# A change to a kernel

A Trainium2 kernel in Tile. Each change is traced through the code before it is run; then its result is given, and at the end why.

## The inputs

From the reference program:

~~~python
D_MODEL = 2048
BATCH = 1
SEQ = 256
DEPTH = 2
N_A_LAYERS = DEPTH // 2
N_B_LAYERS = DEPTH - N_A_LAYERS
NORM_EPS = 1e-6
RWKV_HEAD_SIZE = 64
RWKV_HEADS = D_MODEL // RWKV_HEAD_SIZE
DECAY_LORA = 96
AAA_LORA = 96
MV_LORA = 64
GN_EPS = 64e-5
NSA_HEADS = 16
NSA_GROUPS = 4
NSA_REP = NSA_HEADS // NSA_GROUPS
NSA_HEAD_DIM = D_MODEL // NSA_HEADS
NSA_WIDTH = NSA_HEADS * NSA_HEAD_DIM
KV_WIDTH = NSA_GROUPS * NSA_HEAD_DIM
N_BRANCH = 3
CMP_BLOCK = 32
CMP_STRIDE = 16
CMP_HIDDEN = 256
SEL_BLOCK = 64
SEL_TOP_N = 16
WINDOW = 512
Q_BLOCK = 64
ROPE_DIM = NSA_HEAD_DIM // 4
ROPE_THETA = 500000.0
NEG_INF = -1e30
FORCE_BONUS = 1e4
kernel_name = 'hybrid_rwkv7_nsa_yoco'
_drawn_inputs = setup_inputs
def setup_inputs(seed: int = 0) -> dict:
    key = jax.random.key(seed)
    ks = jax.random.split(key, 32)
    D = D_MODEL
    na, nb = N_A_LAYERS, N_B_LAYERS
    nv = max(na - 1, 0)
    nrm = lambda i, shape, s: jax.random.normal(ks[i], shape, jnp.float32) * s
    return {
        'x': nrm(0, (BATCH, SEQ, D), 1.0),
        'a_norm_g': 1.0 + nrm(1, (na, D), 0.02),
        'a_mu': jax.random.uniform(ks[2], (na, 6, D), jnp.float32),
        'a_w_rkvz': nrm(3, (na, 4, D, D), D ** -0.5),
        'a_w0': jax.random.uniform(ks[4], (na, D), jnp.float32, minval=-6.0, maxval=0.0),
        'a_w1': nrm(5, (na, D, DECAY_LORA), D ** -0.5),
        'a_w2': nrm(6, (na, DECAY_LORA, D), 0.1 * DECAY_LORA ** -0.5),
        'a_a0': nrm(7, (na, D), 0.1),
        'a_a1': nrm(8, (na, D, AAA_LORA), D ** -0.5),
        'a_a2': nrm(9, (na, AAA_LORA, D), 0.1 * AAA_LORA ** -0.5),
        'a_v0': nrm(10, (nv, D), 0.1),
        'a_v1': nrm(11, (nv, D, MV_LORA), D ** -0.5),
        'a_v2': nrm(12, (nv, MV_LORA, D), 0.1 * MV_LORA ** -0.5),
        'a_k_k': 0.85 + nrm(13, (na, D), 0.02),
        'a_k_a': 1.0 + nrm(14, (na, D), 0.02),
        'a_r_k': nrm(15, (na, RWKV_HEADS, RWKV_HEAD_SIZE), 0.1),
        'a_ln_g': 1.0 + nrm(16, (na, D), 0.02),
        'a_ln_b': nrm(17, (na, D), 0.02),
        'a_w_o': nrm(18, (na, D, D), D ** -0.5),
        'kv_norm_g': 1.0 + nrm(19, (D,), 0.02),
        'kv_w': nrm(20, (D, 6 * KV_WIDTH), D ** -0.5),
        'cmp_pe': nrm(21, (2, CMP_BLOCK, NSA_HEAD_DIM), 0.1),
        'cmp_w1': nrm(22, (2, CMP_BLOCK * NSA_HEAD_DIM, CMP_HIDDEN), (CMP_BLOCK * NSA_HEAD_DIM) ** -0.5),
        'cmp_w2': nrm(23, (2, CMP_HIDDEN, NSA_HEAD_DIM), CMP_HIDDEN ** -0.5),
        'b_norm_g': 1.0 + nrm(24, (nb, D), 0.02),
        'b_w_in': nrm(25, (nb, D, 2 * NSA_WIDTH + N_BRANCH * NSA_HEADS), D ** -0.5),
        'b_gate_b': nrm(26, (nb, N_BRANCH * NSA_HEADS), 0.1),
        'b_w_o': nrm(27, (nb, NSA_WIDTH, D), NSA_WIDTH ** -0.5),
        'final_g': 1.0 + nrm(28, (D,), 0.02),
    }
def setup_inputs(seed=0):
    import zlib
    import numpy as np
    out = dict(_drawn_inputs(seed))
    spreads = {}
    factors = {'a_norm_g': 2.949,
     'a_w1': 8.0,
     'a_w2': 8.0,
     'a_a0': 2.905,
     'a_a1': 3.117,
     'a_a2': 3.094,
     'a_k_k': 8.0,
     'a_k_a': 5.961,
     'a_ln_g': 6.762,
     'a_ln_b': 6.572,
     'kv_norm_g': 8.0,
     'cmp_pe': 3.892,
     'b_norm_g': 8.0,
     'b_gate_b': 8.0,
     'final_g': 2.738}
    for name, (base, spread) in spreads.items():
        noise = np.random.default_rng([zlib.crc32(name.encode()), seed]).standard_normal(out[name].shape)
        drawn = base * np.exp(spread * noise) if base else spread * noise
        out[name] = jnp.asarray(drawn.astype(out[name].dtype))
    for name, factor in factors.items():
        out[name] = (out[name] * factor).astype(out[name].dtype)
    return out
~~~

## The kernel

This version passes the check below. Parts that the changes do not touch are left out, as marked.

~~~python
import math
from contextlib import ExitStack
import numpy as np
import concourse.bass as bass
import concourse.tile as tile
from concourse import mybir
from concourse._compat import with_exitstack
F32 = mybir.dt.float32
F32R = mybir.dt.float32r
AF = mybir.ActivationFunctionType
OP = mybir.AluOpType
AX = mybir.AxisListType
PSUM = bass.MemoryType.PSUM
T, D, NK = 256, 2048, 16
LORA = 96
CH = 64
NCH = T // CH
DECAY = math.exp(-0.5)
NEG = -1e30
NCMP = 15
GRP = 4
HEADS = 16
HID = 256
SCALE = 128 ** -0.5
# ... lines 25 to 43 left out
    tt = np.arange(2)[None] * 128 + p[:, None]
# ... lines 45 to 56 left out
RAWB, AHEAD, SPLB = 5, 3, 2
# ... lines 58 to 73 left out
WARM, PRE, KM, MEN = (11, 5, 4, 4), 4, 4, "vsgp"
QTB, QB, PB, TB, OGB, RPB = 1, 8, 3, 3, 1, 1
# ... lines 76 to 88 left out
    def add(self, gen):
        self.bg.append([gen, self.t, None])
# ... lines 91 to 124 left out
class Weights:
# ... lines 126 to 133 left out
    def add(self, ap, per, queue=True):
        n, cols = ap.shape[1:]
        self.pieces.append((ap, per))
        p = len(self.pieces) - 1
        units = [(p, u) for u in range(n // per)]
        if queue:
            self.queue(units)
        return units
# ... lines 142 to 146 left out
    def load(self, n):
        while self.loaded < min(n, len(self.loads)):
            p = self.loads[self.loaded]
            ap, per = self.pieces[p]
            n_, cols = ap.shape[1:]
            t = self.pool.tile([128, 1024], F32, name="wraw", bufs=self.raw_bufs)
            v = t[:, :n_ * cols].rearrange("p (k c) -> p k c", k=n_)
            self.nc.sync.dma_start(v, ap)
            self.raw[p] = [v, n_ // per]
            self.loaded += 1
    def get(self):
        self.ensure(self.taken + self.ahead + 1)
        self.taken += 1
        return self.hl.pop(0)
    def low(self, n=99):
        while self.due and n:
            n -= 1
            lv, src, hv, eng = self.due.pop(0)
            eng.tensor_tensor(lv, src, hv.bitcast(F32), op=OP.subtract)
    def ensure(self, n):
        while self.split < min(n, len(self.order)):
            p, u = self.order[self.split]
            if not self.hold:
                self.low()
            self.load(self.loads.index(p) + self.raw_bufs)
            ap, per = self.pieces[p]
            cols = ap.shape[2]
            src = self.raw[p][0][:, u * per:(u + 1) * per, :]
            pool, bufs = (self.pool, self.ahead + 2) if self.split < self.kept_from else (self.kept_pool, 8)
            hv, lv = [pool.tile([128, 512], F32R, name=nm, bufs=bufs)[:, :per * cols]
                      .rearrange("p (k c) -> p k c", k=per) for nm in ("whi", "wlo")]
            eng = self.nc.gpsimd if self.split in self.on_pool else self.nc.vector
            self.nc.scalar.activation(hv, src, AF.Copy)
            self.due.append((lv, src, hv, eng))
            if not (self.late or self.hold):
                self.low()
            self.hl.append((hv, lv))
            self.raw[p][1] -= 1
            if self.raw[p][1] == 0:
                del self.raw[p]
            self.split += 1
@with_exitstack
def hybrid_kernel(ctx: ExitStack, tc: tile.TileContext, a: dict, out: bass.AP):
    nc = tc.nc
    V, S, G, PE = nc.vector, nc.scalar, nc.gpsimd, nc.tensor
# ... lines 192 to 204 left out
    wpool = ctx.enter_context(tc.tile_pool(name="wpool", bufs=1))
# ... lines 206 to 212 left out
        pool = tc.alloc_tile_pool(name="psum", bufs=1, space=PSUM, reuse_waits="tile")
# ... lines 214 to 216 left out
    psum = open_psum([("bank", n) for n in range(8)])
    pair_tile = lambda n: psum.tile([128, 1024], F32, name=f"pair{n}", bufs=1)
    def accp(name="acc"):
        n = turn.get(name, 0)
        turn[name] = n + 1
        b = role[name]
        return psum.tile([128, 512], F32, name=f"bank{b[n % len(b)]}", bufs=1)
    banks(acc=(0, 1, 2, 3, 4, 5), tp=(6, 7), lora=(7,), warm=(0,), pp=(5,))
    vd = dram.tile([NK, 128, T], F32, name="vd")
    zd = dram.tile([NK, 128, T], F32, name="zd")
    def store_heads(d, nb, tt, t, eng):
        for i in range(2):
            dst = bass.AP(tensor=d.tensor, offset=d.offset + 4 * nb * 128 * T + (2 * tt + i) * CH,
                          ap=[[T, 64], [64 * T, 8], [1, 64]])
            eng.dma_start(dst, t[64 * i:64 * i + 64, :].rearrange("p (n d) -> p n d", d=64))
    W = Weights(tc, wpool, RAWB, AHEAD)
    win = a["b_w_in"][0]
    wr, wk, wv, wz = [a["a_w_rkvz"][0, i] for i in range(4)]
    def by_rows(w, k0, nk, c0, cols):
        return w[k0 * 128:(k0 + nk) * 128, c0:c0 + cols].rearrange("(k p) c -> p k c", p=128)
    def rows(w, c0, cols, queue=True):
        return [u for k in range(0, NK, 2) for u in W.add(by_rows(w, k, 2, c0, cols), 1, queue)]
    def cols128(w, c0):
        for q in range(2):
            W.add(by_rows(w, 8 * q, 8, c0, 128), 4)
    for q in range(4):
        for k in (4 * q, 4 * q + 2):
            first, second = [W.add(wv[(k + i) * 128:(k + i + 1) * 128, 0:1024].rearrange("p (u c) -> p u c", u=2), 1, False)
                             for i in range(2)]
            third = W.add(by_rows(wv, k, 2, 1024, 512), 1, False)
            W.queue(first + third + second)
        for w1 in (a["a_w1"][0], a["a_a1"][0]):
            W.add(by_rows(w1, 4 * q, 4, 0, LORA), 4)
# ... lines 250 to 252 left out
    for nm, i in ZK:
        if nm == "z":
# ... lines 255 to 257 left out
    for j in range(NK):
# ... lines 259 to 261 left out
    ow = {nb: rows(a["a_w_o"][0], 512 * nb, 512, False) for nb in range(1, 4)}
    for n, side in enumerate("LR"):
        ow[side] = [u for k in range(0, NK, 4) for u in W.add(by_rows(a["a_w_o"][0], k, 4, 256 * n, 256), 2, False)]
    for nb, k0, k1 in OSEQ + ((3, 0, 16),):
        W.queue(ow[nb][k0 // 2:k1 // 2] if nb in ("L", "R") else ow[nb][k0:k1])
    kvw = a["kv_w"]
    w1_upto = lambda k: max(0, (k - W1D) * NK // (NK - W1D))
    QB0 = [13, 9, 6, 3, 0, 16]
    for j in range(2):
        rows(kvw, 512 * j, 512)
        w1 = [u for q in range(8) for u in W.add(by_rows(a["cmp_w1"][j], 4 * q, 4, 0, HID), 2, False)]
        for k, u in enumerate(rows(kvw, 1024 + 1024 * j, 512, False)):
            W.queue([u] + w1[w1_upto(k):w1_upto(k + 1)])
    for n in (3, 5):
        rows(kvw, 512 * n, 512)
    for ph in QZ:
        if ph < 10:
            c0 = 128 * QB0[ph]
            rows(win, c0, 128 * QB0[ph - 1] - c0 if ph else 2096 - c0)
        else:
            cols128(win, 2096 + 128 * (ph - 10))
    if APOOL:
        W.on_pool.update(range(len(W.order) - 9 * 16, len(W.order), APOOL))
    for u in range(NK - 2, -1, -2):
        W.queue(W.add(by_rows(a["b_w_o"][0], u, 2, 0, 512), 1, False)[::-1])
    for n in range(1, 3):
        rows(a["b_w_o"][0], 512 * n, 512)
    for k in range(0, NK, 4):
        W.add(by_rows(a["b_w_o"][0], k, 4, 1536, 256), 2)
    W.kept_from = len(W.order)
    for k in range(0, NK, 4):
        W.add(by_rows(a["b_w_o"][0], k, 4, 1792, 256), 2)
    mixp = ctx.enter_context(tc.tile_pool(name="mixp", bufs=1))
    mixed = {}
    phase_done = set()
    ph1 = tc.alloc_tile_pool(name="ph1", bufs=1)
    xn = ph1.tile([128, NK, T + 1], F32, name="xn")
    xx = ph1.tile([128, NK, T], F32, name="xx")
    ph0 = tc.alloc_tile_pool(name="ph0", bufs=1)
    xt = ph0.tile([128, 2, D], F32, name="xt")
    prow = ph0.tile([128, 2, 128], F32, name="prow")
    cst = consts.tile([128, BLOB.shape[1]], F32, name="cst")
    g16 = lambda v: v.rearrange("(j p) -> j p", p=128)
    def load_x(tt, c0, c1):
        nc.sync.dma_start(xt[:, tt, c0:c1], a["x"][0, tt * 128:(tt + 1) * 128, c0:c1])
    nc.sync.dma_start(cst[:, 0:128], a["blob"][:, 0:128])
    load_x(0, 0, 1024)
    load_x(0, 1024, 2048)
# ... lines 310 to 320 stand in the diff
    ident = C("ident")
    ones = ph0.tile([128, 128], F32, name="ones")
    G.memset(ones, 1.0)
# ... lines 324 to 329 stand in the diff
    rs = ph0.tile([128, 2, 2], F32, name="rs")
    prm = consts.tile([128, 2, 128], F32, name="prm")
    prm0, prm1 = prm[:, 0, :], prm[:, 1, :]
    G_A = prm0[:, 0:16]
    MU = [prm0[:, 16 + 16 * i:32 + 16 * i] for i in range(6)]
    KK = prm0[:, 112:128]
    W0, A0, KA, RK, KVG, BG = [prm1[:, 16 * i:16 * i + 16] for i in range(6)]
    G.memset(xn[:, :, 0:1], 0.0)
    G.memset(ss, 0.0)
    def square(tt, c0, c1, i, eng):
        sl = xt[:, tt, c0:c1]
        if eng is S:
            S.activation(sq[:, :c1 - c0], sl, AF.Square, accum_out=ss[:, tt, i:i + 1])
        else:
            V.scalar_tensor_tensor(sqv[:, :c1 - c0], sl, 1.0, sl, op0=OP.mult, op1=OP.mult, accum_out=ss[:, tt, i:i + 1])
    def rstd0(tt):
        V.tensor_reduce(rs[:, tt, 0:1], ss[:, tt, :], axis=AX.X, op=OP.add)
        V.tensor_scalar(rs[:, tt, 0:1], rs[:, tt, 0:1], 1.0 / D, 1e-6, op0=OP.mult, op1=OP.add)
        G.tensor_tensor(rs[:, tt, 1:2], rs[:, tt, 0:1], half[:, 0:1], op=OP.pow)
# ... lines 349 to 351 left out
    def ring(nm, k):
        i = RINGS[nm]
        h = mixp.tile([128, T], F32R, name=f"mh{i}", bufs=NK)
        l = mixp.tile([128, T], F32R, name=f"ml{i}", bufs=NK)
        owners[i].append((nm, k))
        return h, l
    def ring_free(nm):
        o = owners[RINGS[nm]]
        return len(o) < NK or o[-NK] in used or o[-NK][0] in phase_done
    def split_into(src, nm, k):
        h, l = ring(nm, k)
        S.activation(h, src, AF.Copy)
        V.tensor_tensor(l, src, h.bitcast(F32), op=OP.subtract)
        mixed[(nm, k)] = (h, l)
    def mixed_in(nm, k):
        m = ph1.tile([128, T], F32, name="mtmp", bufs=3)
        mu = MU[{"r": 0, "k": 1, "v": 2, "z": 3, "w": 4, "a": 5}[nm]]
        V.scalar_tensor_tensor(m, xx[:, k, :], mu[:, k:k + 1], xn[:, k, 1:], op0=OP.mult, op1=OP.add)
        return m
    def mix(nm, k):
        split_into(mixed_in(nm, k), nm, k)
    def turn_x(kp):
        px = accp("tp")
        for tt in range(2):
            for i in range(2):
                PE.transpose(px[:, i * 256 + tt * 128:i * 256 + tt * 128 + 128],
                             xt[:, tt, (2 * kp + i) * 128:(2 * kp + i + 1) * 128], ident)
# ... lines 379 to 387 stand in the diff
                         xt[:, tt, (2 * kp + i) * 128:(2 * kp + i + 1) * 128], ident)
# ... lines 389 to 394 stand in the diff
    startup = ExitStack()
    startup.enter_context(tc.manual_schedule(engines={dict(v=V, s=S, g=G, p=PE)[c].engine for c in MEN}))
# ... lines 397 to 433 stand in the diff
            banks(tp=(6,))
        px = turned_x[kp] if kp < 2 else turn_x(kp)
        for i in range(2) if kp else ():
            k = 2 * kp + i
            sl = px[:, i * 256:i * 256 + 256]
            norm_x(k, sl, G)
    par = consts.tile([128, 5, 16], F32, name="par")
    W0H, A0H, KAH, KAM, KKN = [par[:, i, :] for i in range(5)]
    def prep_params():
        nc.sync.dma_start(cst[:, 128:], a["blob"][:, 128:])
        for n, v in enumerate((a["a_w0"][0], a["a_a0"][0], a["a_k_a"][0],
                               a["a_r_k"][0].rearrange("h n -> (h n)"), a["kv_norm_g"], a["b_norm_g"][0])):
            nc.sync.dma_start(prow[16 * n:16 * n + 16, 1, :], g16(v))
        pp = accp("tp")
        PE.transpose(pp[:, 0:128], prow[:, 1, :], ident)
        V.tensor_copy(prm1, pp[:, 0:128])
        V.tensor_scalar(par[:, 0, :], W0, 0.5, None, op0=OP.mult)
        V.tensor_scalar(par[:, 1, :], A0, 0.5, None, op0=OP.mult)
        V.tensor_scalar(par[:, 2, :], KA, 0.5, None, op0=OP.mult)
# ... lines 453 to 458 stand in the diff
            if k == KS:
                for i in range(1, 4):
                    for tt in range(2):
                        scale(tt, 512 * i, 512 * i + 512)
            if k % 2 == 0:
                prep(k // 2)
            mix("v", k)
            if k == NK - 1 and KM == NK:
                startup.close()
            yield DV if k > KD else 0.0
        prep_params()
    def mixgen():
        for names in (("w", "a"), ("z",), ("k",), ("r",)):
            for k in range(NK):
                for nm in names:
                    if not ring_free(nm):
                        yield lambda: ring_free(nm)
                    if nm in "wa":
                        while ("v", k) not in mixed:
                            yield 300.0
                    mix(nm, k)
                    yield {"w": DW, "a": DW, "k": DK, "z": DZ, "r": DRM}[nm]
        phase_done.add("mixed")
    sch.add(mixgen_v())
    sch.add(mixgen())
    N256, N512 = 109.0, 216.0
    def need(key):
# ... lines 486 to 495 stand in the diff
            PE.matmul(o, mh[:, ts], wl[:, 0, :], start=False, stop=False)
            yield 2 * ncols / 2.4
            PE.matmul(o, ml[:, ts], wh[:, 0, :], start=False, stop=k == ends[1])
            yield ncols / 2.4
    def rows_block(ps, nm, ncols, down=False, last=False):
        ks = range(NK)[::-1] if down else range(NK)
        for k in ks:
            yield from rows_step(ps, nm, k, W.get(), ncols, (ks[0], ks[-1]))
            if last:
                used.add((nm, k))
    def cols_step(o, nm, q, first=True, **kw):
        wh, wl = W.get()
        for s in range(4):
            k = 4 * q + s
            mh, ml = need((nm, k))
            PE.matmul(o, wh[:, s, :], mh, start=k == 0 and first, stop=False, **kw)
            PE.matmul(o, wh[:, s, :], ml, start=False, stop=False, **kw)
            PE.matmul(o, wl[:, s, :], mh, start=False, stop=k == NK - 1, **kw)
            yield 3 * N256
    def cols_block(nm, o):
        for q in range(4):
            yield from cols_step(o, nm, q)
    def two():
        return [accp() for _ in range(2)]
    def store_v(nb, ps):
        for tt in range(2):
            t = ph0.tile([128, 512], F32, name="vst", bufs=2)
            S.activation(t, ps[tt], AF.Copy)
            store_heads(vd, nb, tt, t, nc.sync)
    def phase_v():
        ps = [two() for _ in range(3)]
# ... lines 527 to 533 stand in the diff
                used.update((nm, k) for k in range(4 * q, 4 * q + 4))
        S.activation(hw, lo[:LORA, 0:T], AF.Tanh)
        S.activation(ha, lo[:LORA, T:], AF.Copy)
        for nb in range(3):
            store_v(nb, ps[nb])
        ps = two()
        yield from rows_block(ps, "v", 512, last=True)
        store_v(3, ps)
        phase_done.add("v")
    hw = consts.tile([LORA, T], F32, name="hw")
    ha = consts.tile([LORA, T], F32, name="ha")
    def phase_z(nb):
        ps = two()
        yield from rows_block(ps, "z", 512)
        for tt in range(2):
            th = kph.tile([128, 512], F32, name="zth", bufs=2)
            S.activation(th, ps[tt], AF.Tanh, scale=0.5)
            S.activation(th, th, AF.Copy, scale=0.5, bias=0.5)
            V.tensor_tensor(th, ps[tt], th, op=OP.mult)
            store_heads(zd, nb, tt, th, nc.sync)
# ... lines 554 to 556 left out
    late = tc.alloc_tile_pool(name="late", bufs=1, side="right")
    kph = tc.alloc_tile_pool(name="kph", bufs=1)
    SPW = 512 + NCH * (CH + 1) + 256 + 256
    spd = dram.tile([16, 128, SPW], F32, name="spd")
    abd = dram.tile([16, 128, T], F32, name="abd")
# ... lines 562 to 572 left out
    def stage_k(j):
        PE, V, S, G = Ranked(nc.tensor, "skPE"), Ranked(nc.vector, "skE"), Ranked(nc.scalar, "skE"), Ranked(nc.gpsimd, "skE")
        yield lambda: j in kdone and (j < KLAG or (j - KLAG) in a1done)
        tmp = lambda name, bufs=2: kph.tile([128, T], F32, name=name, bufs=bufs)
        sp = kph.tile([128, SPW], F32, name="sp", bufs=3)
        abs_ = tmp("abs")
        BK = sp[:, 0:512].rearrange("p (c x t) -> p c x t", c=NCH, x=2)
        pp = sp[:, 512:512 + NCH * (CH + 1)].rearrange("p (c t) -> p c t", c=NCH)
        kr = sp[:, SPW - 512:SPW - 256]
        at = sp[:, SPW - 256:]
# ... lines 583 to 591 left out
        S.activation(ksb, pk, AF.Copy)
        S.activation(sqk, pk, AF.Square, scale=KK[:, j:j + 1])
        rn = accp("rn")
        for tt in range(2):
            PE.matmul(rn[:, 256 + 2 * tt:258 + 2 * tt], sqk[:, tt * 128:(tt + 1) * 128], C("bo"), start=True, stop=True)
# ... lines 597 to 601 left out
        S.activation(thw, la[:, :256], AF.Tanh, scale=0.5, bias=W0H[:, j:j + 1])
        S.activation(tha, la[:, 256:], AF.Tanh, scale=0.5, bias=A0H[:, j:j + 1])
        V.tensor_scalar(sst, rn[:, 256:260].rearrange("p (a b) -> p a b", a=2), 1e-24, None, op0=OP.max)
        G.tensor_tensor(rnt, sst, half[:, 0:4].rearrange("p (a b) -> p a b", a=2), op=OP.pow)
        S.activation(thw, thw, AF.Copy, scale=0.5, bias=0.5)
        cum = tmp("cum")
        V.tensor_tensor_scan(cum, C("rst"), thw, 0.0, op0=OP.mult, op1=OP.add)
        yield 1000.0
        rnx = tmp("rnx")
        S.activation(rnx.rearrange("p (a b n) -> p a b n", a=2, b=2),
                     rnt[:, :, :, None].to_broadcast([128, 2, 2, 64]), AF.Copy)
        for tt in range(2):
            PE.transpose(rn[:, tt * 128:(tt + 1) * 128], rnx[:, tt * 128:(tt + 1) * 128], ident)
        sch.t += 215
        G.memset(pp[:, :, 0:1], 1.0)
        S.activation(pp[:, :, 1:], c3(cum), AF.Exp, scale=-DECAY)
        pinv = tmp("pinv")
        S.activation(pinv, cum, AF.Exp, scale=DECAY)
        an, f = tmp("an"), tmp("f")
        S.activation(an, tha, AF.Copy, scale=-0.5, bias=-0.5)
        S.activation(f, tha, AF.Identity, scale=KAH[:, j:j + 1], bias=KAM[:, j:j + 1])
        V.tensor_tensor(f, ksb, f, op=OP.mult)
# ... lines 624 to 626 left out
        V.tensor_tensor(c3(at), c3(nk), pp[:, :, 0:CH], op=OP.mult)
        V.tensor_tensor(an, nk, an, op=OP.mult)
        S.activation(kr, f, AF.Copy, scale=RK[:, j:j + 1])
        yield 600.0
        for h in range(2):
            r = slice(64 * h, 64 * h + 64)
# ... lines 633 to 637 left out
        for c in range(NCH):
            for h in range(2):
                r = slice(64 * h, 64 * h + 64)
                PE.matmul(ab[r, c * 64:c * 64 + 64], c3(at)[r, c, :], BK[r, c, h, :], start=True, stop=True)
        sch.t += 700
        S.activation(abs_, ab[:, :256], AF.Copy)
# ... lines 644 to 660 left out
    def stage_t(b):
        PE, V, S, G = Ranked(nc.tensor, "stE"), Ranked(nc.vector, "stE"), Ranked(nc.scalar, "stE"), Ranked(nc.gpsimd, "stE")
# ... lines 663 to 667 left out
        X = late.tile([128, 1024], F32, name="invX", bufs=1)
# ... lines 669 to 682 left out
        def view(t, r0, c0, n, step, rows, colsn, tr=False):
# ... lines 684 to 748 left out
    def load_a(U, which="AT"):
        sch.require(lambda: U // 4 in tdone)
        for x in range(2):
            for h in range(2):
                j, at = 2 * U + x, 64 * (h ^ x) + 32
# ... lines 754 to 758 left out
    def load_y(U, eng=G, qs=(1, 0)):
        sch.require(lambda: U // 4 in tdone)
        for q in qs:
            for x in range(2):
                for h in range(2):
                    at = 64 * (h ^ x) + 32 * q
                    eng.dma_start(Yb[U % 2][at:at + 32, x, :, 32 * q:32 * q + 32],
                                inverse(yvd[U // 4], ((2 * U + x) % 8) * 2 + h, q))
    def phase_z3():
        nonlocal A10, T00, vt, zt
        ps = two()
# ... lines 770 to 784 left out
        for tt in range(2):
# ... lines 786 to 794 left out
    for nm, i in ZK:
# ... lines 796 to 799 left out
    scan = tc.alloc_tile_pool(name="scan", bufs=1, reuse_waits="tile")
    psum.release()
    psum = open_psum((("bank", 0), ("bank", 1), ("pair", 2), ("pair", 0), ("pair", 1)))
# ... lines 803 to 807 left out
    UV = [one(f"uv{i}", [128, 2, NCH, 2, 64]) for i in range(2)]
    AMA = [one(f"ama{i}", [128, 2, NCH, 64]) for i in range(2)]
    AMR = [one(f"amr{i}", [128, 2, 2, NCH, 64]) for i in range(2)]
# ... lines 811 to 830 left out
    def load_gb(U):
        for x, h in each:
            for i, v in enumerate((a["a_ln_g"][0], a["a_ln_b"][0])):
                src = bass.AP(tensor=v.tensor, offset=v.offset + U * 256 + x * 128 + h * 64, ap=[[0, 64], [256, NK // 4], [1, 64]])
# ... lines 835 to 846 left out
    def scale_r(U, x):
        if x == 0:
            PCH[U] = scan.tile([128, 2, NCH], F32, name="pc", bufs=3)
        BK, pp, kr, ar = parts(U, x)
# ... lines 851 to 856 left out
    def prep(step, U):
# ... lines 858 to 876 left out
        elif step[0] == "B":
            x = int(step[1])
            BK = parts(U, x)[0]
# ... lines 880 to 884 left out
        elif step[0] == "A":
# ... lines 886 to 889 left out
            BK, pp, kr, ar = parts(U, x)
# ... lines 891 to 899 left out
        else:
            both, m = AT[U]
            i = int(step[1])
            out, src, mask = ((AMR[U % 2][:, i], both[:, 512 * i:512 * i + 512], "mi") if i < 2 else (AMA[U % 2], m, "mst"))
# ... lines 904 to 907 left out
    def removal(U, c):
        uv, px = UV[U % 2], view(U, 0, 64)
        for x, h in each:
            PE.matmul(px[H(x, h), x], AMA[U % 2][:, x, c, :], uv[:, x, c, h, :], start=True, **mm)
    def phase(U, c, p):
        uv, px, pu, pS = UV[U % 2], view(U, 0, 64), view(U, 64, 64), view(U, 128, 64)
        O = view(U, 192 + 64 * c, 64)
        st = SST[U][0] if c else None
        if p == 0:
# ... lines 917 to 926 left out
            X = scan.tile([128, 2, 64], F32, name="X", bufs=2)
# ... lines 928 to 944 left out
                nxt = scan.tile([128, 2, 64], F32, name="S", bufs=3)
# ... lines 946 to 962 left out
    def finish(U, step, xs=slice(0, 2)):
# ... lines 964 to 978 left out
        wide = lambda i: gb[:, i, 2 * (U % 4) + xs.start:2 * (U % 4) + xs.stop, None, :].to_broadcast([128, xs.stop - xs.start, NCH, 64])
# ... lines 980 to 1009 left out
    def half_step(o, k, wh, wl):
        mh, ml = need(("y", k))
        for tt in range(2):
            ts = slice(tt * 128, tt * 128 + 128)
# ... lines 1014 to 1020 left out
        if nb not in ops:
# ... lines 1022 to 1028 left out
        if nb in ("L", "R"):
# ... lines 1030 to 1043 left out
        for nb, k0, k1 in OSEQ:
# ... lines 1045 to 1054 left out
    W.late = True
# ... lines 1056 to 1089 left out
    for tt in range(2):
# ... lines 1091 to 1148 left out
    for _ in dense:
        sch.t += _
        sch.pump()
    W.late = False
# ... lines 1153 to 1155 left out
    def open_kv():
# ... lines 1157 to 1160 left out
        bp = ctx.enter_context(tc.tile_pool(name="bp", bufs=1))
# ... lines 1162 to 1165 left out
        rsh = bp.tile([128, 2, 2], F32, name="rsh")
# ... lines 1167 to 1171 left out
    def residual(nb, ps):
        xl = xlp.tile([128, 2, 512], F32, name="xl", bufs=3)
        nc.sync.dma_start(xl, a["x"][0][:, nb * 512:(nb + 1) * 512].rearrange("(a p) c -> p a c", p=128))
        for tt in range(2):
            pieces = ps[tt] if isinstance(ps[tt], list) else [ps[tt]]
            n = 512 // len(pieces)
            for i, piece in enumerate(pieces):
                sl = xl[:, tt, i * n:i * n + n]
# ... lines 1180 to 1184 left out
    def turn_h(nb, xl):
        for kp in range(2):
# ... lines 1187 to 1192 left out
            for i in range(2):
                k = nb * 4 + 2 * kp + i
                src = pt[:, i * 256:i * 256 + 256]
# ... lines 1196 to 1207 left out
    psum = open_psum([("bank", n) for n in range(8)])
    banks(acc=(0, 1, 2, 3), tp=(6, 7), cmp=(5,))
    for nb in range(3):
# ... lines 1211 to 1213 left out
    for tt in range(2):
# ... lines 1215 to 1218 left out
    RS = [rsh[:, tt, 1:2] for tt in range(2)]
    gbias = bp.tile([128, 48], F32, name="gbias")
    G.dma_start(gbias, bass.AP(tensor=a["b_gate_b"].tensor, offset=a["b_gate_b"].offset, ap=[[0, 128], [1, 48]]))
# ... lines 1222 to 1225 left out
    def rope(t, g, cos, sin, pool, eng, bufs=2):
        x1, x2 = t[:, :, :, 0:16], t[:, :, :, 16:32]
        n = t.shape[1]
        cb = cos.rearrange("p (a d) -> p a d", a=n)[:, :, None, :].to_broadcast([128, n, g, 16])
        sb = sin.rearrange("p (a d) -> p a d", a=n)[:, :, None, :].to_broadcast([128, n, g, 16])
# ... lines 1231 to 1235 left out
        eng.tensor_tensor(x1, w[0], w[1], op=OP.subtract)
# ... lines 1237 to 1244 left out
    PE.transpose(pt0[:, 0:64], perow, ident[:64, :64])
    V.tensor_copy(peT, pt0[:, 0:64])
    cmpx = {}
    def kv_k(which, t):
        rope(t, GRP, C("cos"), C("sin"), kvp, V)
        for gp in range(2):
            pt = accp("tp")
            for i in range(2):
                for tt in range(2):
                    PE.transpose(pt[:, i * 256 + tt * 128:i * 256 + tt * 128 + 128], t[:, tt, 2 * gp + i, :], ident)
            S.activation(KT[:, 2 * gp:2 * gp + 2, :, which * 128:which * 128 + 128],
                         pt.rearrange("p (g s t) -> p g s t", g=2, s=2), AF.Copy)
    def kv_c(j, t):
        CXE = G if CXG else V
        hl = [kvp.tile([128, 16, 2, GRP, NCMP], F32R, name=f"cx{v}", bufs=1) for v in range(2)]
        for gp in range(2):
            pt = accp("tp")
            for i in range(2):
                for tt in range(2):
                    PE.transpose(pt[:, i * 256 + tt * 128:i * 256 + tt * 128 + 128], t[:, tt, 2 * gp + i, :], ident)
            for v in range(2):
                tmp = kvp.tile([128, 16, 2, NCMP], F32, name="cxt", bufs=2)
                src = pt.rearrange("p (g c i) -> p i g c", g=2, i=16)[:, :, :, v:v + NCMP]
                for i in range(2):
                    V.tensor_tensor(tmp[:, :, i, :], src[:, :, i, :],
                                    peT[:, j * 32 + v * 16:j * 32 + v * 16 + 16, None].to_broadcast([128, 16, NCMP]), op=OP.add)
                hi, lo = hl[v][:, :, 0, 2 * gp:2 * gp + 2, :], hl[v][:, :, 1, 2 * gp:2 * gp + 2, :]
                S.activation(hi, tmp, AF.Copy)
                CXE.tensor_tensor(lo, tmp, hi.bitcast(F32), op=OP.subtract)
        cmpx[j] = hl
    def phase_kv(n, j=None):
        ps = two()
        o = None if j is None else accp("cmp")[:120, :HID]
        for k in range(NK):
            yield from rows_step(ps, "kv", k, W.get(), 512)
            for m in range(w1_upto(k), w1_upto(k + 1)) if j is not None else ():
                wh, wl = W.get()
# ... lines 1282 to 1287 left out
        for tt in range(2):
            S.activation(t[:, tt].rearrange("p g d -> p (g d)"), ps[tt], AF.Copy, scale=RS[tt])
        if j is not None:
# ... lines 1291 to 1295 left out
    def compress(j, o):
        PE, V, S, G = Ranked(nc.tensor, "cpPE"), Ranked(nc.vector, "cpPE"), Ranked(nc.scalar, "cpPE"), Ranked(nc.gpsimd, "cpPE")
        t = kvp.tile([120, HID], F32, name="c1", bufs=1)
        S.activation(t, o, AF.Copy)
        pt = accp("tp")
        for m in range(2):
            PE.transpose(pt[:, m * 128:m * 128 + 120], t[:, m * 128:(m + 1) * 128], ident[:120, :120])
# ... lines 1303 to 1306 left out
        S.activation(hs, p3[:, :, 60:120], AF.Copy)
        V.tensor_tensor(hs, p3[:, :, 0:60], hs, op=OP.add)
        S.activation(th, hs, AF.Tanh, scale=0.5)
        V.tensor_scalar(th, th, 0.5, 0.5, op0=OP.mult, op1=OP.add)
        V.tensor_tensor(hs, hs, th, op=OP.mult)
        yield 0.0
        o2 = accp("tp")
        if j == 0:
# ... lines 1315 to 1318 left out
            S.activation(kc[:60, 0, 0, :], o2[:60, :128], AF.Copy)
            rope(kc, 1, C("ccos"), C("csin"), kvp, V)
            yield 0.0
            o3 = accp("tp")
            PE.transpose(o3[:, :60], kc[:60, 0, 0, :], ident[:60, :60])
            V.tensor_copy(KT[:, :, 0, 256:256 + NCMP], o3[:, :60].rearrange("p (g c) -> p g c", g=GRP))
        else:
            for g in range(GRP):
                for m in range(2):
                    PE.matmul(o2[:NCMP, g * 128:(g + 1) * 128], hs[:, m, g * NCMP:(g + 1) * NCMP], cw2[:, 2 + m, :],
                              start=m == 0, stop=m == 1)
            vc = o2[:NCMP].rearrange("p (g d) -> p g d", g=GRP)
            for r0 in (0, 64):
                S.activation(vcs[r0:r0 + NCMP], vc, AF.Copy)
            V.tensor_tensor(vcs[32:32 + NCMP], vc, vcs[0:NCMP].bitcast(F32), op=OP.subtract)
    for ph in (phase_kv(0), phase_kv(2, 0), phase_kv(1), phase_kv(4, 1), phase_kv(3), phase_kv(5)):
        sch.run(ph)
    sch.drain()
    kvp.release()
    at = tc.alloc_tile_pool(name="attn", bufs=1)
# ... lines 1339 to 1344 stand in the diff
        rb = at.tile([128, 128], F32, name="rb", bufs=1)
        V.tensor_copy(rb, RS[tt].to_broadcast([128, 128]))
        PE.transpose(pr[:, tt * 128:(tt + 1) * 128], rb, ident)
    V.tensor_copy(RST, pr[:, :T])
    qd, zdone, kvd, used_q = {}, {}, {}, [0]
    PCS = [at.tile([128, 2, 128], F32R, name=f"pcs{i}") for i in range(4)]
    for t in PCS:
        G.memset(t.bitcast(F32), 0.0)
    def phase_q(n):
        h0 = QB0[n]
        nh = QB0[n - 1] - h0
        nh = nh if n else 3
        nc_ = 128 * nh + (0 if n else 48)
        ps = two()
# ... lines 1359 to 1370 stand in the diff
            pt = accp("PT")[:, :T]
            for tt in range(2):
                PE.transpose(pt[:, tt * 128:tt * 128 + 128], t[:, tt, g, :], ident)
            qh = at.tile([128, T], F32R, name="qh", bufs=QB)
            ql = at.tile([128, T], F32R, name="ql", bufs=QB)
            S.activation(qh, pt, AF.Copy)
            V.tensor_tensor(ql, pt, qh.bitcast(F32), op=OP.subtract)
            qd[h0 + g] = (qh, ql)
    def phase_z(h):
        o = accp("acc")[:, :T]
        yield from cols_block("u", o)
        sch.require(lambda: h + ZB >= HEADS or ("ob", h + ZB) in mixed)
        z = at.tile([128, T], F32, name="zT", bufs=ZB)
        V.tensor_tensor(z, o, RST, op=OP.mult)
        th = at.tile([128, T], F32, name="zth", bufs=2)
        S.activation(th, z, AF.Tanh, scale=0.5)
        V.scalar_tensor_tensor(z, th, 1.0, z, op0=OP.add, op1=OP.mult)
        zdone[h] = z
    def split_kv(g):
        kh, kl = [at.tile([128, 2, 272], F32R, name=n, bufs=2) for n in ("kh", "kl")]
        S.activation(kh, KT[:, g], AF.Copy)
        V.tensor_tensor(kl, KT[:, g], kh.bitcast(F32), op=OP.subtract)
        vh, vl = [at.tile([128, 2, 2, 128], F32R, name=n, bufs=2) for n in ("vh", "vl")]
        for x in range(2):
            S.activation(vh[:, x], Vt[x][:, :, g, :], AF.Copy)
            (G if VLG else V).tensor_tensor(vl[:, x], Vt[x][:, :, g, :], vh[:, x].bitcast(F32), op=OP.subtract)
        kvd[g] = (kh, kl, vh, vl)
    def weigh(h):
        PE, V, S, G = Ranked(nc.tensor, "atPE"), Ranked(nc.vector, "atE"), Ranked(nc.scalar, "atE"), Ranked(nc.gpsimd, "atE")
# ... lines 1400 to 1405 left out
        parts = list(enumerate(((qh, kh), (qh, kl), (ql, kh))))
        for n, (q, k) in parts:
            PE.matmul(sA[:, :272], q[:, 0:128], k[:, 0, :], start=n == 0, stop=n == 2)
        for n, (q, k) in parts:
            PE.matmul(sB, q[:, 128:256], k[:, :, 0:256], start=n == 0, stop=n == 2)
            PE.matmul(sA[:, 272:288], q[:, 128:256], k[:, 0, 256:272], start=n == 0, stop=n == 2)
        used_q[0] += 1
        sch.t += 1000
        yield 300.0
        mx = at.tile([128, 2, 3], F32, name="mx", bufs=2)
        sm = at.tile([128, 2, 3], F32, name="sm", bufs=2)
        vA = sA[:, :256].rearrange("p (x t) -> p x t", x=2)
        vB = sB.rearrange("p (s x t) -> p x s t", s=2, x=2)
        vD = sB[:, 256:].rearrange("p (x t) -> p x t", x=2)
        cb = C("caus")[:, None, :].to_broadcast([128, 2, 128])
# ... lines 1421 to 1458 stand in the diff
        PE, V, S, G = Ranked(nc.tensor, "atPE"), Ranked(nc.vector, "atE"), Ranked(nc.scalar, "atE"), Ranked(nc.gpsimd, "atE")
        g = p // 2
        if g not in kvd:
            split_kv(g)
        P = []
        for h in (2 * p, 2 * p + 1):
            P.append((yield from weigh(h)))
        vh, vl = kvd[g][2:]
        def turned(pieces, exact=False):
            pt = accp("PT")
            for i, piece in enumerate(pieces):
                PE.transpose(pt[:, i * 128:(i + 1) * 128], piece, ident)
            th = at.tile([128, 512], F32R, name="Th", bufs=TB)
            S.activation(th, pt, AF.Copy)
            if exact:
                sch.t += 430
                return th
            tl = at.tile([128, 512], F32R, name="Tl", bufs=TB)
            V.tensor_tensor(tl, pt, th.bitcast(F32), op=OP.subtract)
            sch.t += 430
            return th, tl
        def products(o, v, t, **kw):
            PE.matmul(o, v[0], t[0], start=kw.get("start", False), stop=False)
            PE.matmul(o, v[0], t[1], start=False, stop=False)
            PE.matmul(o, v[1], t[0], start=False, stop=kw.get("stop", False))
        T0 = turned([w for P0, P1, _ in P for w in (P0[:, 0], P1[:, 0, 0:128])])
        yield 500.0
        T1 = turned([w for P0, P1, _ in P for w in (P0[:, 1], P1[:, 1, 0:128])])
        yield 500.0
        if len(tails) >= OGB:
            yield lambda: ready(tails[0])
            yield from flush()
# ... lines 1491 to 1493 left out
        T2 = turned([P1[:, x, 128:256] for x in range(2) for _, P1, _ in P])
        yield 500.0
        products(o, (vh[:, 1, 0], vl[:, 1, 0]), T1)
        T3 = turned([pcs[:, t].bitcast(F32) for _, _, pcs in P for t in range(2)], True)
# ... lines 1498 to 1501 left out
        og = at.tile([128, 2, T], F32, name="og", bufs=OGB)
        S.activation(og, o.rearrange("p (i t) -> p i t", i=2), AF.Copy)
# ... lines 1504 to 1509 left out
    def flush():
        while tails and ready(tails[0]):
            p, og = tails.pop(0)
            for i in range(2)[::-1]:
                G.tensor_tensor(og[:, i], og[:, i], zdone[2 * p + i], op=OP.mult)
                h, l = ring("ob", 2 * p + i)
                S.activation(h, og[:, i], AF.Copy)
                (G if OLG else V).tensor_tensor(l, og[:, i], h.bitcast(F32), op=OP.subtract)
                mixed[("ob", 2 * p + i)] = (h, l)
            yield 300.0
    def attn_all():
        for p in range(HEADS // 2)[::-1]:
            yield from attend(p)
            if OGB == 1:
                yield lambda: ready(tails[0])
            yield from flush()
        while tails:
            yield lambda: ready(tails[0])
            yield from flush()
# ... lines 1529 to 1531 left out
    def open_fin():
        nonlocal fg, h2, fin
        sch.require(lambda: not sch.bg)
        at.release()
# ... lines 1536 to 1542 left out
    def accumulate(tt, ps, c0, cols, i):
        hv = h2[:, tt, c0:c0 + cols]
        V.tensor_tensor(hv, ps, hv, op=OP.add)
        scr = fin.tile([128, 512], F32, name="scr", bufs=2)
        S.activation(scr[:, :cols], hv, AF.Square, accum_out=ssh[:, tt, i:i + 1])
        (G if i < 4 else V).tensor_tensor(hv, hv, fg[:, c0:c0 + cols], op=OP.mult)
    def finish(tt):
        rstd(ssh, rsh, tt)
        for i, (c0, c1) in enumerate(((0, 512), (512, 1024), (1024, 1536), (1536, 2048))):
            hv = h2[:, tt, c0:c1]
            if i % 2:
                S.activation(hv, hv, AF.Copy, scale=RS[tt])
            else:
                V.tensor_scalar(hv, hv, RS[tt], None, op0=OP.mult)
            nc.sync.dma_start(out[0, tt * 128:(tt + 1) * 128, c0:c1], hv)
    def phase_bo():
        for nb in range(3):
            ps = two()
            yield from rows_block(ps, "ob", 512, nb == 0)
            if nb == 0:
                open_fin()
                W.kept_pool = fin
                G.memset(ssh, 0.0)
            for tt in range(2):
                accumulate(tt, ps[tt], nb * 512, 512, nb)
        ps = two()
        for m in range(8):
            wh, wl = W.get()
            for s_ in range(2):
                yield from rows_step(ps, "ob", 2 * m + s_, (wh[:, s_:s_ + 1, :], wl[:, s_:s_ + 1, :]), 256)
        for tt in range(2):
            accumulate(tt, ps[tt][:, :256], 1536, 256, 3)
        ps = two()
        kept = [W.get() for _ in range(8)]
        for tt in range(2):
            o = ps[tt][:, :256]
            ts = slice(tt * 128, tt * 128 + 128)
# ... lines 1580 to 1611 left out
~~~

## The check

Each version is built for the chip and then run in the instruction-level simulator with its race detector on. The run must end, and the outputs must be finite and agree with the reference within bounds. A version can fail by a data race, a semaphore race, a deadlock, NaN or inf, wrong values, a read of memory that it has not written, or a refusal by the build. The simulator fills memory that was never written with NaN and refuses most reads of bytes that still belong to an earlier tile. Tile gives a tile its slot at its first write; tiles of one tag take their slots in the order in which the code first writes them, while other ready work may be reordered; a deadlock over slots is found when the kernel is built. The race detector takes semaphore waits and drains, with what follows from them, as order. Queue order serves between TensorE's matmuls and transposes, except in the row-tile case below; on another engine it does not order a compute instruction's write after an earlier compute instruction's read, whatever the distance. It also counts as data races, when nothing orders them, two engines on one PSUM bank and 32-partition quadrant, reads included; two matmuls from different row tiles of one tiling mode into one bank and quadrant; and two Pool instructions in which different Q7 cores both read or both write the same 16 partitions, the cores being counted from each operand's start partition. A wait on an engine's compute instruction covers its earlier compute instructions. Most reads of SBUF or PSUM bytes last written under another tensor's name are refused, padding included.

## Change 1, to the kernel above

~~~diff
--- before.py
+++ after.py
@@ -310,11 +310,7 @@
     load_x(1, 0, 1024)
     load_x(1, 1024, 1536)
     load_x(1, 1536, 2048)
-    W.load(1)
-    nc.sync.dma_start(prow[0:16, 0, :], g16(a["a_norm_g"][0]))
-    nc.sync.dma_start(prow[16:112, 0, :], a["a_mu"][0].rearrange("i (j p) -> (i j) p", p=128))
-    nc.sync.dma_start(prow[112:128, 0, :], g16(a["a_k_k"][0]))
-    W.load(3)
+    W.load(4)
     def C(name):
         o, n = COLS[name]
         return cst[:, o:o + n]
@@ -324,6 +320,9 @@
     V.memset(prow[96:, 1, :], 0.0)
     half = consts.tile([128, 16], F32, name="half")
     G.memset(half, -0.5)
+    G.dma_start(prow[0:16, 0, :], g16(a["a_norm_g"][0]))
+    G.dma_start(prow[16:112, 0, :], a["a_mu"][0].rearrange("i (j p) -> (i j) p", p=128))
+    G.dma_start(prow[112:128, 0, :], g16(a["a_k_k"][0]))
     sq = ph0.tile([128, 1024], F32, name="sqs")
     sqv = ph0.tile([128, 512], F32, name="sqv")
     ss = ph0.tile([128, 2, 4], F32, name="ss")
@@ -379,9 +378,9 @@
         return px
     warm = accp("warm")[:, :128]
     pp = accp("pp")
-    def keep_warm(n):
+    def keep_warm(n, src=None):
         for _ in range(n):
-            PE.matmul(warm, ones, ones, start=True, stop=True)
+            PE.matmul(warm, ones, ones if src is None else src, start=True, stop=True)
     def turn_half(px, tt, kp):
         for i in range(2):
             PE.transpose(px[kp][:, i * 256 + tt * 128:i * 256 + tt * 128 + 128],
@@ -389,6 +388,9 @@
     def scale(tt, c0, c1):
         sl = xt[:, tt, c0:c1]
         V.tensor_scalar(sl, sl, rs[:, tt, 1:2], None, op0=OP.mult)
+    def scale_s(tt, c0, c1):
+        sl = xt[:, tt, c0:c1]
+        S.activation(sl, sl, AF.Copy, scale=rs[:, tt, 1:2])
     def norm_x(k, px, eng):
         S.activation(xn[:, k, 1:], px, AF.Copy, scale=G_A[:, k:k + 1])
         eng.tensor_tensor(xx[:, k, :], xn[:, k, 0:T], xn[:, k, 1:], op=OP.subtract)
@@ -397,37 +399,61 @@
     if True:
         turned_x = [accp("tp") for _ in range(2)]
         S.activation(sq[:, 0:1], half[:, 0:1], AF.Square)
-        keep_warm(WARM[0])
+        G.tensor_tensor(rs[:, :, 1], half[:, 0:2], half[:, 2:4], op=OP.mult)
+        G.tensor_tensor(rs[:, :, 1], ones[:, 0:2], rs[:, :, 1], op=OP.pow)
+        keep_warm(10)
+        PE.transpose(pp[:, 0:128], prow[:, 0, :], ident)
+        V.tensor_copy(prm0, pp[:, 0:128])
         square(0, 0, 1024, 0, S)
         square(0, 1024, 1536, 1, V)
-        square(0, 1536, 2048, 2, V)
+        square(0, 1536, 2048, 2, S)
+        keep_warm(1)
+        keep_warm(6, xt[:, 0, 1024:1152])
         rstd0(0)
         square(1, 0, 1024, 0, S)
+        scale(0, 0, 256)
+        turn_half(turned_x, 0, 0)
         square(1, 1024, 1536, 1, V)
-        scale(0, 0, 512)
-        for kp in range(2):
-            turn_half(turned_x, 0, kp)
-        keep_warm(WARM[1])
         square(1, 1536, 1792, 2, V)
         square(1, 1792, 2048, 3, S)
-        PE.transpose(pp[:, 0:128], prow[:, 0, :], ident)
-        keep_warm(WARM[2])
         rstd0(1)
+        keep_warm(4)
         W.hold = True
-        W.ensure(PRE)
-        V.tensor_copy(prm0, pp[:, 0:128])
+        h0, l0 = ring("v", 0)
+        m0 = ph1.tile([128, T], F32, name="mtmp", bufs=3)
+        def norm_half(tt):
+            S.activation(xn[:, 0, 1 + 128 * tt:129 + 128 * tt], turned_x[0][:, 128 * tt:128 * tt + 128], AF.Copy, scale=G_A[:, 0:1])
+        def mix_half(tt):
+            ts = slice(128 * tt, 128 * tt + 128)
+            V.tensor_tensor(xx[:, 0, ts], xn[:, 0, ts], xn[:, 0, 1 + 128 * tt:129 + 128 * tt], op=OP.subtract)
+            V.scalar_tensor_tensor(m0[:, ts], xx[:, 0, ts], MU[2][:, 0:1], xn[:, 0, 1 + 128 * tt:129 + 128 * tt], op0=OP.mult, op1=OP.add)
+            S.activation(h0[:, ts], m0[:, ts], AF.Copy)
+        def low_half(tt):
+            ts = slice(128 * tt, 128 * tt + 128)
+            V.tensor_tensor(l0[:, ts], m0[:, ts], h0[:, ts].bitcast(F32), op=OP.subtract)
+        norm_half(0)
+        scale_s(0, 256, 512)
+        turn_half(turned_x, 0, 1)
+        keep_warm(3)
+        W.ensure(1)
+        mix_half(0)
         scale(1, 0, 256)
         turn_half(turned_x, 1, 0)
-        keep_warm(WARM[3])
+        keep_warm(1)
         W.low(1)
-        scale(1, 256, 512)
-        turn_half(turned_x, 1, 1)
-        px = turned_x[0]
-        for k in range(2):
-            norm_x(k, px[:, 256 * k:256 * k + 256], V)
-            m = mixed_in("v", k)
-            W.low(1)
-            split_into(m, "v", k)
+        norm_half(1)
+        low_half(0)
+        W.ensure(2)
+        mix_half(1)
+        W.low(1)
+        low_half(1)
+        mixed[("v", 0)] = (h0, l0)
+        norm_x(1, turned_x[0][:, 256:512], V)
+        W.ensure(3)
+        m = mixed_in("v", 1)
+        W.low(1)
+        split_into(m, "v", 1)
+        scale_s(1, 256, 512)
         W.hold = False
     def prep(kp):
         if kp == 2:
@@ -453,6 +479,7 @@
         V.tensor_scalar(par[:, 3, :], KA, -0.5, 1.0, op0=OP.mult, op1=OP.add)
         V.tensor_scalar(par[:, 4, :], KK, -1.0, None, op0=OP.mult)
     def mixgen_v():
+        yield lambda: "turned" in phase_done
         for k in range(2, NK):
             if k == KM:
                 startup.close()
@@ -486,10 +513,10 @@
         if key not in mixed:
             sch.require(lambda: key in mixed)
         return mixed[key]
-    def rows_step(ps, nm, k, w, ncols, ends=(0, NK - 1)):
+    def rows_step(ps, nm, k, w, ncols, ends=(0, NK - 1), tts=(0, 1)):
         wh, wl = w
         mh, ml = need((nm, k))
-        for tt in range(2):
+        for tt in tts:
             ts = slice(tt * 128, tt * 128 + 128)
             o = ps[tt][:, :ncols]
             PE.matmul(o, mh[:, ts], wh[:, 0, :], start=k == ends[0], stop=False)
@@ -527,7 +554,14 @@
         lo = accp("lora")
         for q in range(4):
             for k in range(4 * q, 4 * q + 4):
-                for nb in ((0, 1, 2), (2, 0, 1))[k % 2]:
+                if k == 0:
+                    w = [W.get() for _ in range(2)]
+                    for tt in range(2):
+                        for nb in range(2):
+                            yield from rows_step(ps[nb], "v", k, w[nb], 512, tts=(tt,))
+                    turn_half(turned_x, 1, 1)
+                    phase_done.add("turned")
+                for nb in ((0, 1, 2), (2, 0, 1))[k % 2] if k else (2,):
                     yield from rows_step(ps[nb], "v", k, W.get(), 512)
             for i, nm in enumerate(("w", "a")):
                 yield from cols_step(lo[:LORA, i * T:(i + 1) * T], nm, q, first=i == 0, skip_group_check=True)
@@ -1339,6 +1373,9 @@
     banks(acc=(0, 1, 2), PT=(3, 4), sA=(5,), sB=(6,), PV=(7,))
     banks(**AB)
     gat = at.tile([128, 2, 48], F32, name="gat")
+    gate = at.tile([128, 2, HEADS, 3], F32, name="gate")
+    rsq = at.tile([128, 2], F32, name="rsq")
+    V.tensor_scalar(rsq, rsh[:, :, 1], SCALE, None, op0=OP.mult)
     RST = at.tile([128, T], F32, name="RST")
     pr = accp("PT")
     for tt in range(2):
@@ -1359,12 +1396,15 @@
         yield from rows_block(ps, "u", nc_)
         t = at.tile([128, 2, 4, 128], F32, name="qt", bufs=QTB)[:, :, :nh, :]
         for tt in range(2):
-            S.activation(t[:, tt], ps[tt][:, :128 * nh].rearrange("p (g d) -> p g d", g=nh), AF.Copy, scale=RS[tt])
+            S.activation(t[:, tt], ps[tt][:, :128 * nh].rearrange("p (g d) -> p g d", g=nh), AF.Copy, scale=rsq[:, tt:tt + 1])
             if n == 0:
                 gl = at.tile([128, 48], F32, name="gl", bufs=2)
                 V.scalar_tensor_tensor(gl, ps[tt][:, 128 * nh:nc_], RS[tt], gbias, op0=OP.mult, op1=OP.add)
                 S.activation(gl, gl, AF.Tanh, scale=0.5)
                 V.tensor_scalar(gat[:, tt, :], gl, 0.25, 0.25, op0=OP.mult, op1=OP.add)
+                by3 = gat[:, tt, :].rearrange("p (h b) -> p h b", b=3)
+                V.tensor_copy(gate[:, tt, :, 0:2], by3[:, :, 1:3])
+                V.tensor_scalar(gate[:, tt, :, 2:3], by3[:, :, 0:1], C("anyv")[:, tt:tt + 1], None, op0=OP.mult)
         rope(t, nh, C("cos"), C("sin"), at, V, RPB)
         sch.require(lambda: HEADS - h0 - used_q[0] <= QB)
         for g in range(nh)[::-1]:
@@ -1421,38 +1461,33 @@
         vc = sA[:, 256:288].rearrange("p (x c) -> p x c", x=2)[:, :, 0:NCMP]
         V.tensor_tensor(vA, vA, cb, op=OP.add)
         V.tensor_tensor(vc, vc, C("vis").rearrange("p (x c) -> p x c", x=2), op=OP.add)
-        V.tensor_reduce(mx[:, 0, 0:2], vA, axis=AX.X, op=OP.max)
-        V.tensor_reduce(mx[:, :, 2], vc, axis=AX.X, op=OP.max)
+        V.tensor_reduce(mx[:, 0, 0:2], vA, axis=AX.X, op=OP.max, negate=True)
+        V.tensor_reduce(mx[:, :, 2], vc, axis=AX.X, op=OP.max, negate=True)
         V.tensor_tensor(vD, vD, cb, op=OP.add)
-        V.tensor_reduce(mx[:, 1, 0:2], vB, axis=AX.XY, op=OP.max)
-        V.tensor_scalar(mx, mx, -SCALE, None, op0=OP.mult)
+        V.tensor_reduce(mx[:, 1, 0:2], vB, axis=AX.XY, op=OP.max, negate=True)
         yield 500.0
         P0 = at.tile([128, 2, 128], F32, name="P0", bufs=PB)
         P1 = at.tile([128, 2, 256], F32, name="P1", bufs=PB)
-        Pc = at.tile([128, 2, 16], F32, name="Pc", bufs=PB)
         for x in range(2):
-            S.activation(P0[:, x], vA[:, x], AF.Exp, scale=SCALE, bias=mx[:, 0, x:x + 1], accum_out=sm[:, 0, x:x + 1])
+            S.activation(vA[:, x], vA[:, x], AF.Exp, bias=mx[:, 0, x:x + 1], accum_out=sm[:, 0, x:x + 1])
         for t in range(2):
-            S.activation(Pc[:, t, 0:NCMP], vc[:, t], AF.Exp, scale=SCALE, bias=mx[:, t, 2:3], accum_out=sm[:, t, 2:3])
+            S.activation(vc[:, t], vc[:, t], AF.Exp, bias=mx[:, t, 2:3], accum_out=sm[:, t, 2:3])
         for x in range(2):
-            S.activation(P1[:, x].rearrange("p (s t) -> p s t", s=2), vB[:, x], AF.Exp, scale=SCALE,
+            S.activation(vB[:, x], vB[:, x], AF.Exp,
                          bias=mx[:, 1, x:x + 1], accum_out=sm[:, 1, x:x + 1])
         rc = at.tile([128, 2, 3], F32, name="rc", bufs=2)
         V.reciprocal(rc, sm)
-        V.tensor_tensor(rc[:, :, 2], rc[:, :, 2], C("anyv"), op=OP.mult)
-        gv = gat[:, :, h * 3:h * 3 + 3]
-        V.tensor_tensor(rc[:, :, 0], rc[:, :, 0], gv[:, :, 1], op=OP.mult)
-        V.tensor_tensor(rc[:, :, 1], rc[:, :, 1], gv[:, :, 2], op=OP.mult)
-        V.tensor_tensor(rc[:, :, 2], rc[:, :, 2], gv[:, :, 0], op=OP.mult)
+        V.tensor_tensor(rc, rc, gate[:, :, h, :], op=OP.mult)
         yield 600.0
         wide = lambda r, n: r[:, :, None].to_broadcast([128, 2, n])
-        V.tensor_tensor(P0, P0, wide(rc[:, 0, 0:2], 128), op=OP.mult)
-        V.tensor_tensor(P1, P1, wide(rc[:, 1, 0:2], 256), op=OP.mult)
-        V.tensor_tensor(Pc[:, :, 0:NCMP], Pc[:, :, 0:NCMP], wide(rc[:, :, 2], NCMP), op=OP.mult)
+        V.tensor_tensor(vc, vc, wide(rc[:, :, 2], NCMP), op=OP.mult)
+        V.tensor_tensor(P0, vA, wide(rc[:, 0, 0:2], 128), op=OP.mult)
+        V.tensor_tensor(P1.rearrange("p x (s t) -> p x s t", s=2), vB,
+                        rc[:, 1, 0:2, None, None].to_broadcast([128, 2, 2, 128]), op=OP.mult)
         pcs = PCS[h % 4]
         S.activation(pcs[:, :, 0:64].rearrange("p t (d c) -> p t d c", d=2)[:, :, :, 0:NCMP],
-                     Pc[:, :, None, 0:NCMP].to_broadcast([128, 2, 2, NCMP]), AF.Copy)
-        V.tensor_tensor(pcs[:, :, 64:64 + NCMP], Pc[:, :, 0:NCMP], pcs[:, :, 0:NCMP].bitcast(F32), op=OP.subtract)
+                     vc[:, :, None, :].to_broadcast([128, 2, 2, NCMP]), AF.Copy)
+        V.tensor_tensor(pcs[:, :, 64:64 + NCMP], vc, pcs[:, :, 0:NCMP].bitcast(F32), op=OP.subtract)
         yield 600.0
         return P0, P1, pcs
     def attend(p):
~~~

### Trace

1. Hunks in order.
- Loads: `W.load(4)` replaces `W.load(1)`/`W.load(3)` (tag `wraw`, 5 slots). Three DMAs into `prow[:, 0, :]` move to the G queue.
- `keep_warm` takes a `src`; `scale_s` is new.
- Startup: reordered squares, early transpose into `pp` (bank 5), first mix of `v` 0 done in halves (`h0`, `l0`, `m0`), `ensure(1..3)`, last half transpose dropped.
- `mixgen_v` first waits for `"turned"`.
- `rows_step` gains `tts`; `phase_v` takes two weights at k=0, then does `turn_half(turned_x, 1, 1)` into bank 7.
- Attention: new tiles `gate` and `rsq`; SCALE folded into q; maxima negated in the reduce; Exp in place in `sA`/`sB` (banks 5, 6); `Pc` removed.

2. Is `prow[:, 0, :]` whole before `PE.transpose(pp[:, 0:128], prow[:, 0, :], ident)`? The DMAs cover rows 0-15, 16-111 and 112-127, all traced before the transpose. The copy to `prm0` now precedes every use of `G_A` and `MU`. `ident` comes from `cst[:, 0:128]`, loaded first. Complete.

3. The new Pool operations: `half[:, 0:2] * half[:, 2:4]` gives 0.25 and `ones ** 0.25` gives 1, both into `rs[:, :, 1]`. `ones` and `half` are memset earlier. `rstd0` overwrites each column before `scale` reads it. Operands are in SBUF and on the same partitions, so each Q7 core stays on its own 16.

4. `keep_warm(6, xt[:, 0, 1024:1152])` writes `warm` (bank 0) with N=128 and reads loaded, unscaled x. Later `scale(tt, 512, 1024...)` writes those bytes, a tracked write after read. `warm` is never read, and its last matmul precedes `phase_v`'s first write of bank 0 on PE.

5. Sums of squares. Row tile 0 fills `ss` entries 0, 1, 2 for columns 0-1023, 1024-1535, 1536-2047, with entry 3 at 0 from the memset. The last now uses `sq[:, :512]` of a 1024-wide tile. Row tile 1 fills 0-3. Both sums are complete.

6. Are columns scaled exactly once before transposing? Row tile 0: 0-255 by `scale`, then `turn_half(.., 0, 0)`; 256-511 by `scale_s`, then `turn_half(.., 0, 1)`. Row tile 1: 0-255 by `scale`, then its turn; 256-511 by `scale_s` at the end of startup, turned in `phase_v`. The KS loop starts at column 512. Each once.

7. Halves of k=0. `turned_x[0]` has i=0 at columns 0-127 (tt 0) and 128-255 (tt 1); `norm_half` reads these. It writes `xn[:, 0, 1:129]`, then `129:257`. `mix_half(0)` reads xn 0-127 and 1-128: column 0 is memset, the rest written. `mix_half(1)` reads 128-255 and 129-256: 128 came from half 0. `low_half` runs after `h0` of the same half is written. `mixed[("v", 0)]` is set after both. `norm_x(1, ...)` reads 256-511, which both turns wrote. PE writes bank 6 between S's reads of it, but all go through one tile, whose accesses Tile orders by bank.

8. Do weights lose a low part, or is a raw slot overwritten early? `ensure(1)`: `load(0+5)`, split 0, one due; `low(1)` takes it. `ensure(2)`: same piece, split 1; `low(1)` takes it. `ensure(3)`: the piece is `third`, index 1, so `load(6)` reuses raw slot 0. Every read of piece 0 (splits 0 and 1, both lows) is already traced. Split 2 then gets its `low(1)`. `hold` becomes False with nothing due.

9. `phase_v` at k=0. First get: `ensure(4)`; second get: `ensure(5)`, filling all five `whi` slots with both taken pairs still unused. Does a sixth split come before their matmuls? The third get calls `ensure(6)`, after the four `rows_step` calls for `w[0]` and `w[1]`. Split 5 reuses slot 0, whose readers come earlier in PE's order. No cycle. `ensure(5)` loads up to 7 pieces: raw slot 1 held `third`, whose units 0 and 1 are split, with `self.low()` called before `self.load`. Closed.

10. Weight order: `first + third + second` for k=0 is (0,u0), (0,u1), (0,third), (1,third), (1,u0), (1,u1). The code takes nb 0, 1, then 2 at k=0, and 2, 0, 1 at k=1. At k=0 `tts=(0,)` then `(1,)` covers both row tiles, each with `start=True` in its own bank. The conditional parses as the tuple choice if k, else `(2,)`. Later k are unchanged.

11. Can waiting on `"turned"` deadlock? At k=0 `need(("v", 0))` is in `mixed`; `("v", 1)` too. The flag is set before `("v", 2)` is needed. PE's transposes wait for `scale_s(1, 256, 512)`, traced earlier on S. `mixgen` may do w and a for k=0, 1 first, then yields 300.0 at k=2. RINGS is left out, so the printed lines do not show whether v shares a ring with w or a. The scheduler body is left out as well, but `stage_k` also begins with a lambda yield.

12. Bank 7: `turned_x[1]` is first written in startup. `lo = accp("lora")` is also bank 7, named before the last `turn_half`. Its first write is `cols_step` after k=3. By then `need(("v", 3))` has forced `prep(1)`, so both norms of `turned_x[1]` are traced. The slot goes over in the right order. Bank 5: `pp`'s copy precedes `ps[2][1]`'s first write.

13. Attention scale: `rsq = rsh[:, :, 1] * SCALE`, [128,2], replaces RS on q; rope and splitting are linear. The masks add -1e30 to scaled scores. In a compressed row the bias takes off the row's own maximum, so the largest term is exp(0)=1 and the sum is at least 1; where nothing is visible, `anyv` then zeroes the row. No inf or NaN. `negate=True` must mean minus the max; the Trainium skill does not say, but the name fits.

14. `gate`: entries 0:2 = by3 1, 2; entry 2 = by3 0 times `anyv[:, tt]`. That equals the old four products with `rc`. Both tt are written in `phase_q(0)` before its heads enter `qd`; every head has h0 ≤ 13 or belongs to that phase. All 48 values per tt are written.

15. In-place Exp: `vA`, `vc`, `vB` are fp32 PSUM, so ScalarE's write is 4-byte and legal. The reads by the maxima are tracked. `vD` aliases `vB` and is finished earlier. `V.tensor_tensor(vc, vc, wide(...))`, P0, P1 and the low `pcs` each have one PSUM input (the skill's PSUM page allows one) and the other in SBUF. Shapes: [128,2,15], [128,2,128], [128,2,2,128]. No GpSimd operand is PSUM. S reads `vc` broadcast after V's scaling of it.

16. Lifetimes: `sA` and `sB` are now held to the end of `weigh`, but the heads run in sequence and all reads are traced before the next head's matmuls. P0 and P1 are fully written by V. Space: `gate` adds 384 bytes, removed `Pc` (3 × 64 words or less, at least 384 bytes) returns it; `rsq` adds a few. Correction: `Pc` is 2×16 fp32 = 128 bytes, three slots, exactly 384 unpadded. Growth is tiny.

17. Weighing: no fault found. The riskiest new access is the deferred `turn_half(turned_x, 1, 1)` into bank 7, beside `lo`. It is closed by `yield lambda: "turned" in phase_done` and by `need` forcing `prep(1)` before `lo`'s first write. Remaining doubt lies in unseen scheduler lines, the rings and the pool space. The forecast is a pass.

Verdict before the run: it passes the check (chance of passing: 82 in 100).

### Result

The version passed the check.

## Why change 1 passed

A near version read memory that it had not written, or went out of bounds:

~~~text
RuntimeError: Attempt to read data for psum tensor bank7_124 (id: 4) accessed memory that's partially uninitialized
~~~

From that version to this one:

~~~diff
--- before.py
+++ after.py
@@ -480,4 +480,5 @@
         V.tensor_scalar(par[:, 4, :], KK, -1.0, None, op0=OP.mult)
     def mixgen_v():
+        yield lambda: "turned" in phase_done
         for k in range(2, NK):
             if k == KM:
@@ -560,4 +561,5 @@
                             yield from rows_step(ps[nb], "v", k, w[nb], 512, tts=(tt,))
                     turn_half(turned_x, 1, 1)
+                    phase_done.add("turned")
                 for nb in ((0, 1, 2), (2, 0, 1))[k % 2] if k else (2,):
                     yield from rows_step(ps[nb], "v", k, W.get(), 512)
~~~

`turned_x[1]` is the second `tp` tile, so it is bank 7, with `banks(tp=(6, 7))`. Startup fills only its row-tile-0 halves, by `turn_half(turned_x, 0, 1)`. The other halves, columns 128-255 and 384-511, come from `turn_half(turned_x, 1, 1)`, now inside `phase_v` after four `rows_step` calls.

Its reader sits in another generator. `mixgen_v` at k=2 calls `prep(1)`, which takes `turned_x[1]` and passes 256 columns per k to `norm_x`. What keeps the two in trace order is `yield lambda: "turned" in phase_done`, with `phase_done.add("turned")` directly after the transposes.

The near version lacks exactly these two lines, and its message reports `bank7_124` partially uninitialized. Likely the reader is the activation in `norm_x`, traced while half of its columns had no writer. Dependencies come from accesses in the order the code makes them, so a read traced before its write is not made to wait for that write. The simulator's refusal of unwritten bytes is the check's rule.

The wait does not starve `phase_v`. Before setting the flag it needs only `("v", 0)`, mixed in startup. At k=3, `need(("v", 3))` has required both norms of `turned_x[1]`, before `cols_step` first writes `lo` in the same bank.

On a chip. No chip run of this version is shown, and a pass in the simulator leaves that open.

The trace in hindsight. The forecast was right. Step 12, with step 17, decided it: the deferred transpose into bank 7 was named as the riskiest access and tied to the flag.

Step 4 is false in "Later `scale(tt, 512, 1024...)` writes those bytes": columns 1024-1151 are written by the i=2 call, `scale(0, 1024, 1536)`. Step 16's "3 × 64 words or less" was corrected there to 3 × 128 = 384 bytes.

Step 11 rested on the left-out scheduler and `RINGS`; step 13 took `negate=True` from its name. The pass settles these for this check: the lambda yield holds the generator back, no deadlock arises, the values agree and the space suffices.

To carry over. When a producer moves out of straight-line startup code into one generator while its reader stays in another, check that a flag set after the write holds the reader back, and that nothing before the flag needs that reader's result.
